# A change to a kernel

A Trainium2 kernel in raw Bass. Each change is traced through the code before it is run; then its result is given, and at the end why.

## The inputs

From the reference program:

~~~python
D_MODEL = 1024
BATCH = 1
SEQ = 1024
DEPTH = 1
GRID_W = 64
CTX_LEN = 256
N_MOD = 6
EPS = 1e-6
RW_HEAD_DIM = 64
RW_HEADS = (D_MODEL // 2) // RW_HEAD_DIM
RW_WIDTH = RW_HEADS * RW_HEAD_DIM
RW_DECAY_LORA = 64
RW_AAA_LORA = 64
RW_GATE_LORA = 128
RW_GN_EPS = 1e-5 * RW_HEAD_DIM
CONV_K = 3
HG_KEY_DIM = 64
HG_VAL_DIM = 64
HG_HEADS = (D_MODEL // 2) // HG_VAL_DIM
HG_KWIDTH = HG_HEADS * HG_KEY_DIM
HG_VWIDTH = HG_HEADS * HG_VAL_DIM
HG_CHUNK = 32
D_MIX = RW_WIDTH + HG_VWIDTH
IN_SPLITS = (RW_WIDTH, RW_WIDTH, RW_WIDTH, 2 * RW_DECAY_LORA, 2 * RW_AAA_LORA, RW_GATE_LORA,
             HG_KWIDTH, HG_KWIDTH, HG_KWIDTH, HG_VWIDTH, HG_VWIDTH)
P_IN = sum(IN_SPLITS)
N_EXPERTS = 64
N_GROUPS = 8
TOPK_GROUPS = 4
TOP_K = 8
D_EXPERT = D_MODEL // 4
D_SHARED = D_MODEL // 4
ROUTE_SCALE = 2.5
MOE_BLOCK = 256
CONV_WIDTH = 4
MIX_WIDTH = 2 * D_MODEL
ATT_HEAD_DIM = 64
ATT_WIDTH = MIX_WIDTH // 4
ATT_HEADS = ATT_WIDTH // ATT_HEAD_DIM
Q_BLOCK = 128
SSD_HEAD_DIM = 64
def setup_inputs(seed=0):
    out = dict(first_inputs(seed))
    for name, value in second_inputs(seed + 1).items():
        if name != "x":
            out[name + "_2"] = value
    return out
def setup_inputs(seed=0):
    import zlib
    import numpy as np
    out = dict(_drawn_inputs(seed))
    spreads = {}
    factors = {'rw_lnx_g': 2.978,
     'rw_lnx_b': 5.606,
     'hg_norm_g': 2.914,
     'q_norm_g_2': 8.0,
     'k_norm_g_2': 8.0,
     'ssd_conv_b_2': 3.518,
     'lru_b_a_2': 63.082,
     'lru_b_x_2': 29.348}
    for name, (base, spread) in spreads.items():
        noise = np.random.default_rng([zlib.crc32(name.encode()), seed]).standard_normal(out[name].shape)
        drawn = base * np.exp(spread * noise) if base else spread * noise
        out[name] = jnp.asarray(drawn.astype(out[name].dtype))
    for name, factor in factors.items():
        out[name] = (out[name] * factor).astype(out[name].dtype)
    return out
~~~

## The kernel

This version passes the check below. Parts that the changes do not touch are left out, as marked.

~~~python
from contextlib import ExitStack
import concourse.bass as bass
from concourse import mybir
import numpy as np
F32 = mybir.dt.float32
F32R = mybir.dt.float32r
BF16 = mybir.dt.bfloat16
I32 = mybir.dt.int32
U32 = mybir.dt.uint32
ALU = mybir.AluOpType
ACT = mybir.ActivationFunctionType
AX = mybir.AxisListType
P = 128
BANK = 512
D = 1024
KD = D // P
SEQ = 1024
CTX = 256
TOK = CTX + SEQ
GRID_W = 64
GRID_H = SEQ // GRID_W
HEAD = 64
HEADS = 8
WID = HEADS * HEAD
# ... lines 25 to 29 left out
HG_CHUNK = 32
# ... lines 31 to 40 left out
N_EXPERTS = 64
# ... lines 42 to 61 left out
def chunks(n, size=BANK):
# ... lines 63 to 73 left out
class Stage:
# ... lines 75 to 82 left out
    def sb(self, name, shape, dt=F32):
        return self.ctx.enter_context(self.nc.sbuf_tensor(f"{self.name}_{name}", shape, dt))
    def psum(self, name, shape):
        return self.ctx.enter_context(self.nc.psum_tensor(f"{self.name}_{name}", shape, F32))
# ... lines 87 to 98 left out
def constant_tiles(nc, ctx):
    def sb(name, shape):
        return ctx.enter_context(nc.sbuf_tensor(name, shape, F32))
# ... lines 102 to 128 left out
    for half in range(2):
        rows = slice(half * HEAD, (half + 1) * HEAD)
# ... lines 131 to 139 left out
        for half in range(2):
# ... lines 141 to 154 left out
def modulation(nc, consts, c, c_ctx, w_mod, b_mod, mods):
    GROUPS, APART, RING = 4, 32, 8
    PARTS = N_MOD * D // (GROUPS * BANK)
    with Stage(nc, "mod") as st:
# ... lines 159 to 161 left out
        bias, res = st.sb("bias", [P, PARTS, BANK]), st.sb("res", [P, PARTS, BANK])
# ... lines 163 to 167 left out
        def rows(g, n=2):
# ... lines 169 to 214 left out
def project_first(nc, consts, x, cx, mods, norm_g, w, par, rw, hg):
    HALF = TOK // 2
    WIDE = HALF + GRID_W
# ... lines 218 to 220 left out
    PER = len(kinds)
# ... lines 222 to 234 left out
    with Stage(nc, "front") as st:
# ... lines 236 to 291 left out
        def at(s, kind, lag=0):
# ... lines 293 to 305 left out
        def around(n):
            out = []
            top, rows, first = (CTX, 6, 0) if n < QT else (0, 10, 1)
# ... lines 309 to 431 left out
        def _(pe):
# ... lines 433 to 444 left out
            def product(s):
                kind = kinds[s % PER][0]
                if kind in ("k", "r", "v"):
                    first, size = 0, WIDE // 2
                else:
                    first, size = offset(s // PER * QT), HALF // 2
# ... lines 451 to 511 left out
        def _(act):
            def high(s):
                act.wait_ge(w_ready[s % 2], 16 * (s // 2 + 1))
                nc.scalar.copy(w_high[:, s % 2], wt[:, s % 2]).then_inc(w_rounded, 1)
            def norm(half):
                for j in range(NT + 1):
                    t = half * NT + j
                    if j < NT:
# ... lines 520 to 525 left out
                        nc.scalar.activation(ms[0:size, t % 2, 1:2], ms[0:size, t % 2, 0:1], ACT.Sqrt, scale=1.0 / D,
                                             bias=ms[0:size, t % 2, 3:4]).then_inc(rooted, 1)
# ... lines 528 to 537 left out
            def keys(n, d):
# ... lines 539 to 541 left out
                nc.scalar.activation(b(("kd0", "kd1")[d]), b(("sa0", "sa1")[d]), ACT.Identity, scale=cols[:, n % QT, KA:KA + 1],
                                     bias=cols[:, n % QT, OMKA:OMKA + 1]).then_inc(kd_made[d], 1)
            def factors(n, d):
# ... lines 545 to 550 left out
                nc.scalar.activation(b(inc), b(inc), ACT.Exp, scale=-C).then_inc(exps[d], 1)
# ... lines 552 to 561 left out
            for s in range(N):
# ... lines 563 to 574 left out
                elif kind == "ad":
                    nc.scalar.copy(two(b("ad")), src).then_inc(evicted, 1)
                elif kind == "gd":
                    nc.scalar.activation(two(b("gd")), src, ACT.Sigmoid).then_inc(evicted, 1)
                elif kind in ("k", "r", "v"):
# ... lines 580 to 582 left out
                    nc.scalar.copy(two(raw[:, j, :]), wide).then_inc(evicted, 1)
# ... lines 584 to 598 left out
                elif kind in ("ff", "fb"):
# ... lines 600 to 602 left out
                    nc.scalar.activation(two(hh(("kf0", "kf1")[d])), src, ACT.Sigmoid, scale=-1.0)
# ... lines 604 to 611 left out
                if kind == "k":
                    nc.scalar.activation(two(b("sw0")), take(n, 0), ACT.Sigmoid, bias=cols[:, i, W0:W0 + 1]).then_inc(aux_act, 1)
                elif kind == "r":
# ... lines 615 to 617 left out
                    nc.scalar.activation(two(b("sa0")), ready, ACT.Sigmoid, bias=cols[:, i, A0:A0 + 1]).then_inc(aux_act, 1)
# ... lines 619 to 621 left out
                elif kind == "v":
# ... lines 623 to 625 left out
                    nc.scalar.activation(b("sq"), b("sq"), ACT.Exp, scale=-0.5).then_inc(kk_rooted, 1)
                elif kind == "q":
# ... lines 628 to 630 left out
                    nc.scalar.activation(two(b("sw1")), ready, ACT.Sigmoid, bias=cols[:, i, W0 + 1:W0 + 2]).then_inc(aux_act, 1)
                elif kind == "ff":
                    nc.scalar.activation(two(b("sa1")), take(n, 4), ACT.Sigmoid, bias=cols[:, i, A0 + 1:A0 + 2]).then_inc(aux_act, 1)
                    keys(n, 1)
                    factors(n, 0)
                elif kind == "fb":
                    for d in range(2):
                        lf = hh(("lf0", "lf1")[d])
                        act.drain()
                        nc.scalar.activation(lf, lf, ACT.Ln, scale=lb[:, i, 3, d:d + 1], bias=lb[:, i, 2, d:d + 1]).then_inc(h_ln[d], 1)
# ... lines 641 to 643 left out
                    nc.scalar.copy(two(b("gt")), ready).then_inc(aux_act, 1)
# ... lines 645 to 650 left out
        def _(dve):
# ... lines 652 to 739 left out
            for j, size in enumerate((RW_CHUNK, HG_CHUNK)):
# ... lines 741 to 822 left out
        self.at = {}
        for n in range(units):
            for name in steps_of(n):
                self.at[n, name] = len(self.at) + 1
    def wait(self, eng, sem, n, name):
        if n >= 0:
            eng.wait_ge(sem, self.at[n, name])
def rwkv_mix(nc, consts, rw, par, mix):
    PAIRS = TILES // 2
    UNITS = 2 * PAIRS
# ... lines 833 to 843 stand in the diff
        at, cb, bkT, ck = (each(n, [P, 8, HEAD]) for n in ("at", "cb", "bkT", "ck"))
        T, TT, W = (each(n, [P, 8, HEAD]) for n in ("T", "TT", "W"))
        X = each("X", [P, 3, 8, HEAD])
        wu = each("wu", [P, 8, P])
        m, nn, q = (each(n, [P, 2, 4, HEAD]) for n in ("m", "n", "q"))
        yi = each("yi", [P, 2, 4, HEAD])
        S = each("S", [P, 2, 4, 2, HEAD])
        yacc = each("yacc", [P, LAT_TILES, P])
        res = each("res", [P, SEQ])
        stat = each("stat", [P, 4, 2 * LAT_TILES])
        bg = each("bg", [P, 2, SEQ])
        lnx = st.sb("lnx", [P, 2, QT])
        ps = [st.psum(f"ps{u}", [P, 4, BANK]) for u in range(2)]
        once = st.sem("once")
        loaded = [[st.sem(f"loaded{u}{z}") for z in range(2)] for u in range(2)]
        bg_loaded = [st.sem(f"bg_loaded{u}") for u in range(2)]
# ... lines 860 to 866 stand in the diff
            return n % PAIRS == PAIRS - 1
        def second(n):
            return n % PAIRS > PAIRS // 2
        def slots(n):
            out = ["turn", "prodb", "prodk", "zed", "t0"]
            for l in range(1, LEVELS + 1):
                out += [f"w{l}", f"t{l}"]
            out += ["wup", "mn"] + (["intra"] if latent(n) else []) + ["c0"] + (["query"] if latent(n) else []) + ["c1", "c2"]
# ... lines 875 to 878 left out
        def pe_steps(n):
            out = ["ta", "tb", "tk", "tv", "prodb", "prodk", "zed", "t0"]
            for l in range(1, LEVELS + 1):
                out += [f"w{l}"] + ([f"t{l}"] if l < LEVELS else []) + [f"tt{l}"]
# ... lines 883 to 885 left out
        def dve_steps(n):
            out = ["tb", "at", "cb", "bk", "ck"]
            for l in range(1, LEVELS + 1):
# ... lines 889 to 892 left out
        def act_steps(n):
            out = ["ta", "tk", "tv", "zed", "t0"] + [f"t{l}" for l in range(1, LEVELS)]
            return out + ["wup"] + (["y"] if latent(n) else []) + (["square", "root", "back"] if last(n) else [])
        def pool_steps(n):
            out = ["tt"] + [f"x{l}" for l in range(1, LEVELS + 1)]
            return out + (["y"] if second(n) else []) + (["gate"] if last(n) else [])
        PE, DV, AC, PO = (Counts(UNITS, f) for f in (pe_steps, dve_steps, act_steps, pool_steps))
# ... lines 900 to 916 left out
        def mask(k, rows=slice(0, P), es=slice(0, 4)):
            v = consts["rw_mask"][rows, k, es].rearrange("p e (o t) -> p e o t", o=1)
            return v.broadcast_to([v.shape[0], v.shape[1], 2, HEAD])
        def half(c):
            return slice(c * HEAD, (c + 1) * HEAD)
        def crosses(l):
            return tuple(sorted(set(SWAPPED[l - 1]) ^ set(SWAPPED[l])))
        def by_bank(across):
            return list(zip([e for e in range(4) if e not in across], across))
# ... lines 926 to 928 left out
        def pair_of_banks(b, bank):
            return b[:, bank:bank + 2, 0:4 * HEAD].rearrange("p f (i t) -> p f i t", i=2)
        def sides(tile, across):
            pattern = {(2, 3): "p (f i x) -> p f i x", (1, 3): "p (i f x) -> p f i x"}[across]
            return tile[:].rearrange("p k t -> p (k t)").rearrange(pattern, i=2, f=2)
        eye8 = over(consts["eye"][:, :], 8)
        @block.sync
        def _(sp):
            sp.dma_start(lnx[:, 0, :], column(par["lnx_g"])).then_inc(once, 16)
            sp.dma_start(lnx[:, 1, :], column(par["lnx_b"])).then_inc(once, 16)
            for n in range(UNITS):
                z = n % 2
                for u in range(2):
                    PE.wait(sp, products[u], n - 2, "prodk")
                    DV.wait(sp, by_vector[u], n - 2, "c2" if last(n - 2) else "c3")
                    rows = slice(group(n, u) * P, (group(n, u) + 1) * P)
                    for d in range(2):
                        tk = slice(first_tile(n, d) * P, first_tile(n, d) * P + 2 * P)
# ... lines 947 to 952 stand in the diff
                        if n > PAIRS:
                            sp.wait_ge(stored[u], 16)
                        for j, name in enumerate(("bonus", "gate")):
                            sp.dma_start(bg[u][:, j, :], rw[name][rows, :]).then_inc(bg_loaded[u], 16)
                if n == PAIRS + 1 or n == UNITS - 1:
                    g = 0 if n == PAIRS + 1 else 1
                    for u in range(2):
                        PO.wait(sp, by_pool[u], (g + 1) * PAIRS - 1, "gate")
                        r = slice((2 * u + g) * P, (2 * u + g + 1) * P)
                        sp.dma_start(mix[r, :], res[u][:, :]).then_inc(stored[u], 16)
# ... lines 963 to 965 left out
        def _(pe):
            def body(n, p, u, b):
                z = n % 2
                x = src[u][:, z]
                def crossed(bank, lhs, rhs, at_other, across):
                    for i, pair in enumerate(by_bank(across)):
                        for h in range(2):
                            for f, e in enumerate(pair):
                                for c in range(2):
                                    at = 1 - c if e in at_other else c
                                    k, to = 2 * e + h, (2 * i + h) * HEAD
                                    op = nc.tensor.matmul(b[half(1 - at if f else at), bank + f, to:to + HEAD],
# ... lines 978 to 998 stand in the diff
                        op.then_inc(products[u], 1)
                elif p in ("prodb", "prodk"):
                    j, bank = (2, 0) if p == "prodb" else (3, 2)
                    if p == "prodb":
                        AC.wait(pe, by_scalar[u], n, "ta")
                        DV.wait(pe, by_vector[u], n, "tb")
                    else:
                        AC.wait(pe, by_scalar[u], n, "tv")
                    for e in range(4):
                        for c in range(2):
                            tk = slice((e % 2) * P + c * HEAD, (e % 2) * P + (c + 1) * HEAD)
                            for h in range(2):
                                op = nc.tensor.matmul(b[half(c), bank + h, e * P:(e + 1) * P], x[half(h), j, e // 2, tk],
                                                      x[half(h), 0:2, e // 2, tk], start=True, stop=True)
                    op.then_inc(products[u], 1)
                elif p == "t0":
                    PO.wait(pe, by_pool[u], n, "tt")
                    DV.wait(pe, by_vector[u], n, "cb")
# ... lines 1017 to 1027 stand in the diff
                    PO.wait(pe, by_pool[u], n, f"x{l}")
                    AC.wait(pe, by_scalar[u], n, f"t{l - 1}")
                    crossed(0, X[u][:, l % 3], T[u], (), SWAPPED[l - 1]).then_inc(products[u], 1)
                elif p[0] == "t":
                    l = int(p[1])
                    DV.wait(pe, by_vector[u], n, f"w{l}")
                    if l < LEVELS:
                        crossed(0, TT[u], W[u], SWAPPED[l - 1], SWAPPED[l - 1]).then_inc(products[u], 1)
                    if l == 1:
                        AC.wait(pe, by_scalar[u], n, "zed")
                    crossed(2, W[u], TT[u], SWAPPED[l - 1], crosses(l)).then_inc(products[u], 1)
# ... lines 1039 to 1045 stand in the diff
                    for k in range(8):
                        h, e = k % 2, k // 2
                        for c in range(2):
                            nc.tensor.matmul(b[half(h), 1 + c, e * HEAD:(e + 1) * HEAD], wu[u][half(c), k, 0:HEAD],
                                             bT[u][half(c), e, half(h)], start=True, stop=True)
                    for k in range(8):
                        h, e = k % 2, k // 2
                        for c in range(2):
                            to = b[half(h), 1 + c, (4 + e) * HEAD:(5 + e) * HEAD]
                            nc.tensor.matmul(to, bT[u][half(c), e, half(h)], wu[u][half(c), k, HEAD:P], start=True, stop=False)
                            op = nc.tensor.matmul(to, kT[u][half(c), e, half(h)], vT[u][half(c), e, half(h)],
# ... lines 1057 to 1071 stand in the diff
                            op = nc.tensor.matmul(b[half(h), 2 + c, e * HEAD:(e + 1) * HEAD], wu[u][half(c), k, 0:HEAD],
                                                  cb[u][half(c), k, :], start=True, stop=True)
                    op.then_inc(products[u], 1)
                elif p[0] == "c":
                    s = int(p[1])
                    DV.wait(pe, by_vector[u], n, f"c{s - 1}" if s else "n")
                    for d in range(2):
                        t, c = chunk_of(s, d)
                        for h in range(2):
                            op = nc.tensor.matmul(b[half(h), 1, (2 * s + d) * HEAD:(2 * s + d + 1) * HEAD],
                                                  m[u][half(h), c, 2 * d + t, :], S[u][half(h), z, s, d, :], start=True, stop=True)
# ... lines 1083 to 1095 stand in the diff
                    DV.wait(pe, by_vector[u], n, "norm")
                    for t in range(LAT_TILES):
                        op = nc.tensor.transpose(b[:, t // 4, (t % 4) * P:(t % 4 + 1) * P], yacc[u][:, t, :], consts["ident"][:, :])
                    op.then_inc(products[u], 1)
            interleaved(body)
        @block.scalar
        def _(act):
            act.wait_ge(once, 32)
            def body(n, p, u, b):
                def to(out, in_, name):
                    PE.wait(act, products[u], n, name)
                    nc.scalar.copy(out, in_).then_inc(by_scalar[u], 1)
                if p == "turn":
                    to(az[u][:, :, 0:HEAD], b[:, 0, :].rearrange("t (k i) -> t k i", k=8), "ta")
                    to(kT[u][:].rearrange("t e k -> t (e k)"), b[:, 2, :], "tk")
                    to(vT[u][:].rearrange("t e k -> t (e k)"), b[:, 3, :], "tv")
                elif p in ("t0", "t1", "t2", "t3", "t4"):
# ... lines 1113 to 1124 stand in the diff
                    if n > PAIRS:
                        act.wait_ge(stored[u], 16)
                    nc.scalar.activation(res[u][:, :], yacc[u][:].rearrange("p t k -> p (t k)"), ACT.Square)\
                        .then_inc(by_scalar[u], 1)
                elif p == "root":
                    DV.wait(act, by_vector[u], n, "var")
                    nc.scalar.activation(stat[u][:, 2, :], stat[u][:, 1, :], ACT.Sqrt).then_inc(by_scalar[u], 1)
                elif p == "back":
# ... lines 1133 to 1140 stand in the diff
        def _(dve):
            def body(n, p, u, b):
                z = n % 2
                x = src[u][:, z]
                def heads(ap):
                    return ap.rearrange("p t (h v) -> p (t h) v", h=2)
                def masked(out, bank, side, k, step, name):
                    PE.wait(dve, products[u], n, step)
                    v = b[:, bank:bank + 2, :].rearrange("p h (e j t) -> p e h j t", e=4, j=2)[:, :, :, side, :]
                    nc.vector.tensor_tensor(combos(out[u][:]), v, mask(k), ALU.mult).then_inc(by_vector[u], 1)
                if p == "turn":
                    if n % PAIRS == 0:
                        PE.wait(dve, products[u], n - 2, "inter")
                        nc.vector.memset(S[u][:, z, 0], 0.0)
                    PE.wait(dve, products[u], n, "tb")
                    nc.vector.tensor_copy(bT[u][:].rearrange("t e k -> t (e k)"), b[:, 1, :]).then_inc(by_vector[u], 1)
                elif p == "prodb":
                    masked(at, 0, 0, MASK_AFTER, "prodb", "at")
                    masked(cb, 0, 1, MASK_FROM, "prodb", "cb")
                elif p == "prodk":
                    masked(bkT, 2, 0, MASK_AFTER, "prodk", "bk")
                    masked(ck, 2, 1, MASK_FROM, "prodk", "ck")
                elif p[0] == "w" and p != "wup":
                    PE.wait(dve, products[u], n, p)
                    nc.vector.tensor_tensor(sides(W[u], SWAPPED[int(p[1]) - 1]), pair_of_banks(b, 0),
                                            eye8, ALU.add)\
                        .then_inc(by_vector[u], 1)
                elif p[0] == "t" and p != "t0":
                    PE.wait(dve, products[u], n, "t" + p)
                    across = crosses(int(p[1]))
                    if across == (1, 2):
                        for f, es in enumerate(zip(*by_bank(across))):
                            op = nc.vector.tensor_copy(TT[u][:].rearrange("p k t -> p (k t)").rearrange("p (e x) -> p e x", e=4)[:, part(es)],
                                                       b[:, 2 + f, 0:4 * HEAD].rearrange("p (i t) -> p i t", i=2))
                        op.then_inc(by_vector[u], 1)
                    else:
# ... lines 1177 to 1183 stand in the diff
                        m[u][:], b[:, 1:3, 0:4 * HEAD].rearrange("p c (e t) -> p c e t", e=4),
                        eye8.rearrange("p (c e) t -> p c e t", c=2), ALU.add).then_inc(by_vector[u], 1)
                    nc.vector.tensor_tensor(
                        nn[u][:], b[:, 1:3, 4 * HEAD:].rearrange("p c (e t) -> p c e t", e=4),
                        tot[u][:, z].rearrange("p (e c o) -> p c e o", e=4, o=1).broadcast_to([P, 2, 4, HEAD]),
                        ALU.mult).then_inc(by_vector[u], 1)
                elif p == "query":
                    PE.wait(dve, products[u], n, p)
                    nc.vector.tensor_tensor(
                        q[u][:], x[:, 1].rearrange("p d (t c k) -> p c (d t) k", t=2, c=2),
                        b[:, 2:4, 0:4 * HEAD].rearrange("p c (e t) -> p c e t", e=4), ALU.add).then_inc(by_vector[u], 1)
                elif p[0] == "c":
                    s = int(p[1])
                    PE.wait(dve, products[u], n, p)
# ... lines 1198 to 1204 left out
                    op.then_inc(by_vector[u], 1)
                elif p == "inter":
                    PE.wait(dve, products[u], n, p)
                    if second(n):
                        PO.wait(dve, by_pool[u], n, "y")
                    for d in range(2):
                        t = first_tile(n, d) - CTX_TILES
                        op = nc.vector.tensor_tensor(
                            yacc[u][:, t:t + 2, :].rearrange("p t (h v) -> p h t v", h=2),
                            b[:, 2:4, 2 * d * HEAD:(2 * d + 2) * HEAD].rearrange("p h (t v) -> p h t v", t=2),
                            yi[u][:, :, 2 * d:2 * d + 2, :], ALU.add)
                    op.then_inc(by_vector[u], 1)
                elif p == "mean":
# ... lines 1218 to 1222 left out
                    nc.vector.tensor_tensor(heads(yacc[u][:]), heads(yacc[u][:]), last_of(stat[u][:, 0, :], HEAD), ALU.subtract)\
                        .then_inc(by_vector[u], 1)
                elif p == "var":
                    AC.wait(dve, by_scalar[u], n, "square")
                    nc.vector.tensor_reduce(stat[u][:, 1, :], res[u][:, :].rearrange("p (t v) -> p t v", v=HEAD), AX.X, ALU.add)
                    dve.drain()
                    nc.vector.tensor_scalar(stat[u][:, 1, :], stat[u][:, 1, :], 1.0 / HEAD, RW_GN_EPS, ALU.mult, ALU.add)\
                        .then_inc(by_vector[u], 1)
                elif p == "norm":
                    AC.wait(dve, by_scalar[u], n, "root")
                    nc.vector.reciprocal(stat[u][:, 3, :], stat[u][:, 2, :])
                    dve.drain()
                    nc.vector.tensor_tensor(heads(yacc[u][:]), heads(yacc[u][:]), last_of(stat[u][:, 3, :], HEAD), ALU.mult)\
                        .then_inc(by_vector[u], 1)
            interleaved(body)
        @block.gpsimd
        def _(pool):
            def body(n, p, u, b):
                def level(out, l):
                    return nc.gpsimd.tensor_tensor(combos(out), combos(at[u][:]), mask(MASK_LEVEL + l), ALU.mult)
                def first_level(to, at_rows, es):
                    pool.drain()
                    nc.gpsimd.tensor_tensor(combos(TT[u][:])[to, es], combos(at[u][:])[at_rows, es],
                                            mask(MASK_LEVEL, at_rows, es), ALU.mult)
                if p == "prodb":
                    DV.wait(pool, by_vector[u], n, "at")
                    DV.wait(pool, by_vector[u], n - 1, f"tt{LEVELS}")
                    PE.wait(pool, products[u], n - 1, "wup")
# ... lines 1251 to 1254 left out
                    nc.gpsimd.tensor_tensor(TT[u][:], TT[u][:], eye8, ALU.add).then_inc(by_pool[u], 1)
                    for l in range(1, 4):
                        level(X[u][:, l % 3], l).then_inc(by_pool[u], 1)
                elif p in ("w1", "w2"):
                    l = int(p[1]) + 3
                    PE.wait(pool, products[u], n, p)
                    level(X[u][:, l % 3], l).then_inc(by_pool[u], 1)
                elif p == "intra" and second(n):
                    AC.wait(pool, by_scalar[u], n, "y")
                    DV.wait(pool, by_vector[u], n - 1, "y")
                    for d in range(2):
                        t = first_tile(n, d) - CTX_TILES
                        v = yi[u][:, :, 2 * d:2 * d + 2, :]
                        op = nc.gpsimd.tensor_tensor(v, v, yacc[u][:, t:t + 2, :].rearrange("p t (h v) -> p h t v", h=2), ALU.add)
                    op.then_inc(by_pool[u], 1)
                elif p == "gate":
                    AC.wait(pool, by_scalar[u], n, "back")
                    pool.wait_ge(bg_loaded[u], 32 * (n // PAIRS + 1))
                    nc.gpsimd.tensor_tensor(res[u][:, :], res[u][:, :], bg[u][:, 0, :], ALU.add)
                    pool.drain()
                    nc.gpsimd.tensor_tensor(res[u][:, :], res[u][:, :], bg[u][:, 1, :], ALU.mult).then_inc(by_pool[u], 1)
            interleaved(body)
def hgrn_mix(nc, consts, hg, par, mix):
    NC = P // HG_CHUNK
    UNITS = 2 * TILES
# ... lines 1280 to 1295 left out
    event = {e: k for k, e in enumerate(events)}
    with Stage(nc, "hgmix") as st:
        src = [st.sb(f"src{d}", [P, 2, 4, QT, 2 * P]) for d in range(2)]
# ... lines 1299 to 1301 left out
        rows = st.sb("rows", [P, TILES, WID])
# ... lines 1303 to 1314 left out
        loaded = [[st.sem(f"loaded{d}{u}") for u in range(2)] for d in range(2)]
# ... lines 1316 to 1319 left out
        def half(h):
            return slice(h * HEAD, (h + 1) * HEAD)
# ... lines 1322 to 1331 left out
        def _(sp):
            def factors(r2, d):
                first = min(tile_of(4 * r2 + d), tile_of(4 * r2 + 2 + d)) * P
                tk = slice(first, first + 2 * P)
                for k, name in enumerate(("kh", "qs", "ks", "qc")):
                    if r2 or k == 0:
                        sp.dma_start(src[d][:, r2 % 2, k], hg[name][d, :, tk].rearrange("(j p) t -> p j t", p=P))\
                            .then_inc(loaded[d][r2 % 2], 16)
# ... lines 1340 to 1363 left out
        def _(pe):
            def turn(e):
# ... lines 1366 to 1369 left out
                else:
                    r2, d = n // 4, n % 2
                    pe.wait_ge(loaded[d][r2 % 2], 16 if r2 == 0 else 64 * ((r2 + 1) // 2) + (16 if r2 % 2 == 0 else 0))
# ... lines 1373 to 1387 left out
            def contributions(n):
# ... lines 1389 to 1392 left out
                for j in range(QT):
                    for w in range(NC):
                        tk = slice(w * HG_CHUNK, (w + 1) * HG_CHUNK)
                        for h in range(2):
                            at = slice(j * P + h * HEAD, j * P + (h + 1) * HEAD)
                            op = nc.tensor.matmul(kv[half(h), w, j * HEAD:(j + 1) * HEAD], kht[tk, n % 2, at], rows[tk, t, at],
# ... lines 1399 to 1446 left out
        def _(act):
            act.wait_ge(eps_made, 1)
            def output(n):
                if FIRST <= n < SECOND:
                    act.wait_ge(o_ready, n - FIRST + 1)
                    nc.scalar.copy(yacc[:, :, latent(n)], cells(po[:, :])).then_inc(o_copied, 1)
# ... lines 1453 to 1458 left out
            for k, (kind, n) in enumerate(events):
# ... lines 1460 to 1464 left out
                if kind == "i":
                    nc.scalar.copy(rows[:, n, :], turns[:, :]).then_inc(turns_read, 1)
                elif kind == "kh":
                    nc.scalar.copy(kht[:, n % 2, :], turns[:, :]).then_inc(turns_read, 1)
                else:
# ... lines 1470 to 1473 left out
                    nc.scalar.activation(sq[:, u], sq[:, u], ACT.Exp, scale=-0.5).then_inc(rooted, 1)
# ... lines 1475 to 1521 left out
def linear_tokens(nc, name, act, w, resid, out):
# ... lines 1523 to 1525 left out
    UNITS = LAT_TILES * U
    STEPS = 4
    with Stage(nc, name) as st:
# ... lines 1529 to 1571 left out
        def _(act_e):
            def factor(q):
# ... lines 1574 to 1576 left out
                nc.scalar.copy(a_high[:, q % 3], a[:]).then_inc(a_rounded, 1)
            factor(0)
            for k in range(KT):
                act_e.wait_ge(w_loaded[k % STEPS], 16 * (k // STEPS + 1))
                nc.scalar.copy(w_high[:, k], raw[:, k % STEPS, :]).then_inc(w_rounded, 1)
# ... lines 1582 to 1623 left out
def output_route(nc, consts, mix, w, resid, mods, norm_g, router_w, router_b, x1, yn, sh_w, tb, table):
# ... lines 1625 to 1628 left out
    with Stage(nc, "out1") as st:
        w_high, w_low = (st.sb(n, [P, KD, D], F32R) for n in ("w_high", "w_low"))
        raw, rows, h2, wgu = tb["raw"], tb["rows"], tb["h2"], tb["sh_wgu"]
# ... lines 1632 to 1634 left out
        gained, gain, scale, shift = (rows[:, j, :] for j in range(4))
        ms = st.sb("ms", [P, 2, 4])
        rw = st.sb("rw", [P, KD, N_EXPERTS])
# ... lines 1638 to 1643 left out
        before, base = st.sb("before", [P, P]), st.sb("base", [P, N_EXPERTS])
# ... lines 1645 to 1659 left out
        to, tok = tb["to"], tb["tok"]
# ... lines 1661 to 1940 left out
EXPERTS_AHEAD = 4
# ... lines 1942 to 1949 left out
def shared_expert(nc, consts, total, wdn, exp_w, yn, tb, table):
# ... lines 1951 to 1953 left out
    with Stage(nc, "shared") as st:
# ... lines 1955 to 1967 left out
        loaded, gu_ready, sg_ready, hid_ready, y_ready, y_used = (
            st.sem(n) for n in ("loaded", "gu_ready", "sg_ready", "hid_ready", "y_ready", "y_used"))
# ... lines 1970 to 1983 left out
                    sp.sem_inc(tb["loaded"][e], 16)
# ... lines 1985 to 2101 left out
def routed_experts(nc, consts, yn, tb, routed, total):
# ... lines 2103 to 2108 left out
    with Stage(nc, "routed") as st:
# ... lines 2110 to 2127 left out
        loaded = tb["loaded"]
# ... lines 2129 to 2151 left out
        def _(sp):
            def first(e, w):
# ... lines 2154 to 2198 left out
        def _(pe):
# ... lines 2200 to 2223 left out
            def body(j, b, r):
                first = isinstance(j, int) and j == 0
# ... lines 2226 to 2352 left out
def first_block(nc, consts, i, s):
    mods, mix, x1 = s["mods"], s["mix"], s["x1"]
    rw, hg = s["rw"], s["hg"]
# ... lines 2356 to 2364 left out
def moe_block(nc, consts, i, s):
    mods, x1 = s["mods"], s["x1"]
    with ExitStack() as ctx:
        def sb(name, shape, dt=F32):
            return ctx.enter_context(nc.sbuf_tensor("moe_" + name, shape, dt))
        tb = {"slots": sb("slots", [P, BLOCKS + 4, 2]), "owner": sb("owner", [1, BLOCKS + 1], I32),
              "done": sb("done", [1, N_EXPERTS], I32), "counts": sb("counts", [P, N_EXPERTS]), "tok": sb("tok", [P, LAT_TILES]),
              "to": sb("to", [P, LAT_TILES * TOP_K], U32),
              "sent": [ctx.enter_context(nc.semaphore(f"rows_sent{u}")) for u in range(IN_FLIGHT)],
              "placed": ctx.enter_context(nc.semaphore("rows_placed")), "xg": sb("xg", [P, 2, D + N_EXPERTS]),
              "idx": [sb(f"idx{b}", [P, 1], U32) for b in range(4)], "idx_made": ctx.enter_context(nc.semaphore("idx_made")),
              "gathered": [ctx.enter_context(nc.semaphore(f"gathered{u}")) for u in range(2)]}
# ... lines 2377 to 2383 left out
        tb["loaded"] = [ctx.enter_context(nc.semaphore(f"exp_loaded{w}")) for w in range(EXPERTS_AHEAD)]
# ... lines 2385 to 2409 left out
def attention(nc, consts, proj, at, mix, next_loads):
# ... lines 2411 to 2421 left out
    with Stage(nc, "attn") as st:
# ... lines 2423 to 2428 left out
        res = st.sb("res", [P, 2, SEQ])
        after = st.sb("after", [P, P])
# ... lines 2431 to 2583 left out
class SsdFirst:
    def __init__(self, nc, ctx):
        def sb(name, shape):
            return ctx.enter_context(nc.sbuf_tensor("ssd_" + name, shape, F32))
# ... lines 2588 to 2592 left out
        self.rows_loaded, self.x_loaded, self.z_loaded, self.da_loaded, self.small = (
            ctx.enter_context(nc.semaphore("ssd_" + n)) for n in ("rows_loaded0", "x_loaded0", "z_loaded0", "da_loaded", "small"))
# ... lines 2595 to 2634 left out
        px, py, pst = (st.psum(n, [P, 2, BANK]) for n in ("px", "py", "pst"))
# ... lines 2636 to 3293 left out
def second_block(nc, consts, i, s, out):
# ... lines 3295 to 3301 left out
    with ExitStack() as ctx:
        first = SsdFirst(nc, ctx)
# ... lines 3304 to 3308 left out
def two_blocks(nc, i, out):
    def dram(name, shape):
        return nc.dram_tensor(name, shape, F32, kind="Internal").ap()
    rw = {n: dram("rw_" + n, (2, WID, TOK)) for n in ("a", "r", "b", "k")}
# ... lines 3313 to 3356 left out
~~~

## The check

Each version is built for the chip and then run in the instruction-level simulator with its race detector on. The run must end, and the outputs must be finite and agree with the reference within bounds. A version can fail by a data race, a semaphore race, a deadlock, NaN or inf, wrong values, a read of memory that it has not written, or a refusal by the build. The simulator fills memory that was never written with NaN and refuses most reads of bytes that still belong to an earlier tile.

## Change 1, to the kernel above

~~~diff
--- before.py
+++ after.py
@@ -833,11 +833,12 @@
     MASK_AFTER, MASK_FROM, MASK_LEVEL = 0, 1, 2
     LEVELS = 5
     OFFSET = 11
-    SWAPPED = [(2, 3), (1, 3), (2, 3), (1, 3), (2, 3), ()]
+    SWAPPED = [(2, 3), (1, 3), (2, 3), (1, 3), (2, 3), (1, 3)]
+    ODD = SWAPPED[LEVELS]
     with Stage(nc, "rwmix") as st:
         def each(name, shape):
             return [st.sb(f"{name}{u}", shape) for u in range(2)]
-        src = each("src", [P, 2, 5, 2, 2 * P])
+        src = each("src", [P, 2, 6, 2, 2 * P])
         tot = each("tot", [P, 2, 8])
         az = each("az", [P, 8, P])
         bT, kT, vT = each("bT", [P, 4, P]), each("kT", [P, 4, P]), each("vT", [P, 4, P])
@@ -860,7 +861,7 @@
         stored = [st.sem(f"stored{u}") for u in range(2)]
         products, by_vector, by_scalar, by_pool = ([st.sem(f"{n}{u}") for u in range(2)]
                                                    for n in ("products", "by_vector", "by_scalar", "by_pool"))
-        LOADS = 10 + 2
+        LOADS = 10 + 6 + 2
         def latent(n):
             return n % PAIRS > 0
         def last(n):
@@ -947,6 +948,9 @@
                         for j, name in enumerate(("a", "r", "b", "k")):
                             sp.dma_start(src[u][:, z, j, d, :], rw[name][d, rows, tk]).then_inc(loaded[u][z], 16)
                         sp.dma_start(src[u][:, z, 4, d, :], rw["v"][rows, tk]).then_inc(loaded[u][z], 16)
+                        for to, first, size in ((0, 0, P), (P, P + HEAD, HEAD), (P + HEAD, P, HEAD)):
+                            sp.dma_start(src[u][:, z, 5, d, to:to + size], rw["a"][d, rows, tk.start + first:tk.start + first + size])\
+                                .then_inc(loaded[u][z], 16)
                         ch = slice(first_tile(n, d) * 2, first_tile(n, d) * 2 + 4)
                         sp.dma_start(tot[u][:, z, 4 * d:4 * d + 4], rw["tot"][d, rows, ch]).then_inc(loaded[u][z], 16)
                     if n % PAIRS == 2:
@@ -978,21 +982,14 @@
                                                           lhs[half(at), k, :], rhs[half(at), k, :] if rhs is not None else
                                                           consts["eye"][half(at), :], start=True, stop=True)
                     return op
-                def diag(bank, lhs, rhs, n_col=HEAD, per_bank=8):
-                    for k in range(8):
-                        for c in range(2):
-                            to = (k % per_bank) * n_col
-                            op = nc.tensor.matmul(b[half(c), bank + k // per_bank, to:to + n_col], lhs[half(c), k, :],
-                                                  rhs[half(c), k, :], start=True, stop=True)
-                    return op
                 if p == "turn":
                     pe.wait_ge(loaded[u][z], (n // 2 + 1) * (16 * LOADS))
-                    for j, name in ((0, "ta"), (2, "tb"), (3, "tk"), (4, "tv")):
-                        if j == 0:
+                    for j, name in ((5, "ta"), (2, "tb"), (3, "tk"), (4, "tv")):
+                        if j == 5:
                             DV.wait(pe, by_vector[u], n - 1, "norm" if last(n - 1) else "y" if latent(n - 1) else "c3")
                             if last(n - 1):
                                 AC.wait(pe, by_scalar[u], n - 1, "back")
-                        bank = (0, 0, 1, 2, 3)[j]
+                        bank = {5: 0, 2: 1, 3: 2, 4: 3}[j]
                         for e in range(4):
                             op = nc.tensor.transpose(b[:, bank, e * P:(e + 1) * P], x[:, j, e // 2, (e % 2) * P:(e % 2 + 1) * P],
                                                      consts["ident"][:, :])
@@ -1017,11 +1014,13 @@
                     crossed(0, TT[u], None, SWAPPED[0], SWAPPED[0]).then_inc(products[u], 1)
                 elif p == "zed":
                     DV.wait(pe, by_vector[u], n, "ck")
-                    for k in range(8):
-                        h, e = k % 2, k // 2
-                        for c in range(2):
-                            op = nc.tensor.matmul(b[half(c), 2, k * HEAD:(k + 1) * HEAD], bkT[u][half(c), k, :],
-                                                  vT[u][half(c), e, half(h)], start=True, stop=True)
+                    for i, pair in enumerate(by_bank(ODD)):
+                        for h in range(2):
+                            for f, e in enumerate(pair):
+                                for c in range(2):
+                                    to = (2 * i + h) * HEAD
+                                    op = nc.tensor.matmul(b[half(1 - c if f else c), 2 + f, to:to + HEAD], bkT[u][half(c), 2 * e + h, :],
+                                                          vT[u][half(c), e, half(h)], start=True, stop=True)
                     op.then_inc(products[u], 1)
                 elif p[0] == "w" and p != "wup":
                     l = int(p[1])
@@ -1039,7 +1038,14 @@
                 elif p == "wup":
                     DV.wait(pe, by_vector[u], n, f"tt{LEVELS}")
                     AC.wait(pe, by_scalar[u], n, f"t{LEVELS - 1}")
-                    diag(1, TT[u], az[u], P, 4).then_inc(products[u], 1)
+                    for i, pair in enumerate(by_bank(ODD)):
+                        for h in range(2):
+                            for f, e in enumerate(pair):
+                                for c in range(2):
+                                    at, k, to = 1 - c if f else c, 2 * e + h, (2 * i + h) * P
+                                    op = nc.tensor.matmul(b[half(c), 1 + f, to:to + P], TT[u][half(at), k, :], az[u][half(at), k, :],
+                                                          start=True, stop=True)
+                    op.then_inc(products[u], 1)
                 elif p == "mn":
                     DV.wait(pe, by_vector[u], n, "wup")
                     AC.wait(pe, by_scalar[u], n, "wup")
@@ -1057,15 +1063,23 @@
                                                   start=False, stop=True)
                     op.then_inc(products[u], 1)
                 elif p == "intra":
-                    for k in range(8):
-                        h, e = k % 2, k // 2
-                        for c in range(2):
-                            to = b[half(c), 0, (4 * h + e) * HEAD:(4 * h + e + 1) * HEAD]
-                            nc.tensor.matmul(to, cb[u][half(c), k, :], wu[u][half(c), k, HEAD:P], start=True, stop=False)
-                            op = nc.tensor.matmul(to, ck[u][half(c), k, :], vT[u][half(c), e, half(h)], start=False, stop=True)
+                    for i, pair in enumerate(by_bank(ODD)):
+                        for h in range(2):
+                            at = (2 * h + i) * HEAD
+                            for f, e in enumerate(pair):
+                                for c in range(2):
+                                    to = b[half(1 - c if f else c), 3 * f, at:at + HEAD]
+                                    nc.tensor.matmul(to, cb[u][half(c), 2 * e + h, :], wu[u][half(c), 2 * e + h, HEAD:P],
+                                                     start=True, stop=False)
+                            for f, e in enumerate(pair):
+                                for c in range(2):
+                                    to = b[half(1 - c if f else c), 3 * f, at:at + HEAD]
+                                    op = nc.tensor.matmul(to, ck[u][half(c), 2 * e + h, :], vT[u][half(c), e, half(h)],
+                                                          start=False, stop=True)
                     op.then_inc(products[u], 1)
                 elif p == "query":
                     DV.wait(pe, by_vector[u], n, "n")
+                    AC.wait(pe, by_scalar[u], n, "y")
                     for k in range(8):
                         h, e = k % 2, k // 2
                         for c in range(2):
@@ -1083,13 +1097,12 @@
                     op.then_inc(products[u], 1)
                 elif p == "inter":
                     DV.wait(pe, by_vector[u], n, "c2")
-                    AC.wait(pe, by_scalar[u], n, "y")
                     for s in range(4):
                         for d in range(2):
                             t, c = chunk_of(s, d)
                             e = 2 * d + t
                             for h in range(2):
-                                op = nc.tensor.matmul(b[half(c), 2 + h, e * HEAD:(e + 1) * HEAD], q[u][half(h), c, e, :],
+                                op = nc.tensor.matmul(b[half(1 - c if e in ODD else c), 2 + h, e * HEAD:(e + 1) * HEAD], q[u][half(h), c, e, :],
                                                       S[u][half(h), z, s, d, :], start=True, stop=True)
                     op.then_inc(products[u], 1)
                 elif p == "back":
@@ -1113,12 +1126,19 @@
                     l = max(int(p[1]), 1)
                     to(sides(T[u], SWAPPED[l - 1]), pair_of_banks(b, 0), p)
                 elif p == "zed":
-                    to(az[u][:, :, HEAD:P], b[:, 2, :].rearrange("p (k t) -> p k t", k=8), p)
+                    PE.wait(act, products[u], n, p)
+                    for f in range(2):
+                        op = nc.scalar.copy(az[u][:].rearrange("p (i f h) t -> p f i h t", f=2, h=2)[:, f, :, :, HEAD:P],
+                                            b[:, 2 + f, 0:4 * HEAD].rearrange("p (i h t) -> p i h t", i=2, h=2))
+                    op.then_inc(by_scalar[u], 1)
                 elif p == "wup":
-                    to(wu[u][:, 0:4, :].rearrange("p k t -> p (k t)"), b[:, 1, :], p)
+                    to(sides(wu[u], ODD)[:, 0], b[:, 1, :].rearrange("p (i x) -> p i x", i=2), p)
                 elif p == "intra":
                     PE.wait(act, products[u], n, p)
-                    nc.scalar.copy(yi[u][:].rearrange("p h e t -> p (h e t)"), b[:, 0, :]).then_inc(by_scalar[u], 1)
+                    for f in range(2):
+                        op = nc.scalar.copy(yi[u][:].rearrange("p h (i f) t -> p f h i t", f=2)[:, f],
+                                            b[:, 3 * f, 0:4 * HEAD].rearrange("p (h i t) -> p h i t", h=2, i=2))
+                    op.then_inc(by_scalar[u], 1)
                 elif p == "square":
                     DV.wait(act, by_vector[u], n, "mean")
                     PO.wait(act, by_pool[u], n - PAIRS, "gate")
@@ -1133,8 +1153,12 @@
                     PE.wait(act, products[u], n, "back")
                     g = group(n, u)
                     for k in range(2):
-                        op = nc.scalar.activation(res[u][:, k * BANK:(k + 1) * BANK], b[:, k, :], ACT.Identity,
-                                                  bias=lnx[:, 1, g:g + 1], scale=lnx[:, 0, g:g + 1])
+                        out = res[u][:, k * BANK:(k + 1) * BANK].rearrange("p (t f c x) -> p f c t x", t=2, f=2, c=2)
+                        in_ = b[:, k, :].rearrange("p (t f c x) -> p f c t x", t=2, f=2, c=2)
+                        for f in range(2):
+                            for c in range(2):
+                                op = nc.scalar.activation(out[:, f, c], in_[:, f, 1 - c if f else c], ACT.Identity,
+                                                          bias=lnx[:, 1, g:g + 1], scale=lnx[:, 0, g:g + 1])
                     op.then_inc(by_scalar[u], 1)
             interleaved(body)
         @block.vector
@@ -1177,7 +1201,7 @@
                         nc.vector.tensor_copy(sides(TT[u], across), pair_of_banks(b, 2)).then_inc(by_vector[u], 1)
                 elif p == "wup":
                     PE.wait(dve, products[u], n, p)
-                    nc.vector.tensor_copy(wu[u][:, 4:8, :].rearrange("p k t -> p (k t)"), b[:, 2, :]).then_inc(by_vector[u], 1)
+                    nc.vector.tensor_copy(sides(wu[u], ODD)[:, 1], b[:, 2, :].rearrange("p (i x) -> p i x", i=2)).then_inc(by_vector[u], 1)
                 elif p == "mn":
                     PE.wait(dve, products[u], n, p)
                     nc.vector.tensor_tensor(
~~~

### Trace

1. Hunks in order.
- SWAPPED[5] becomes (1,3), named ODD; `src` gains slot 5.
- LOADS becomes 18.
- Three more DMAs per d fill slot 5 from `rw["a"]`.
- `diag` goes; "turn" takes "ta" from slot 5.
- PE "zed": banks 2 and 3. "wup": banks 1 and 2, new row halves.
- "intra": banks 0 and 3. "query" gains a wait on scalar "y". "inter" loses it and swaps output halves for odd e.
- ACT: "zed", "wup", "intra" and "back" re-indexed. DVE: "wup" re-indexed.

2. Load counts. Per d there are 4 + 1 + 3 + 1 = 9 DMAs, so 18 for a unit, and `LOADS = 10 + 6 + 2` is 18. The PE wait is 288 for n = 0, 1 and 576 for n = 2, 3. Slot 5 of z is refilled for n only after "prodk" of n-2, later on PE than the transposes that read it. Columns 0..127 come straight, 128..191 from 192..255, 192..255 from 128..191, so all 256 are written before "ta".

3. Space. `src` is 2·6·2·256·4 = 24576 bytes per u. The other printed tiles come to 63808 per u, so both give 176768, plus 32 for `lnx`. Against about 208 KiB some 36 KB remains for constants, whose sizes are left out. Growth is 8192 bytes.

4. Does the last level leave TT as "wup" expects? `crosses(5)` is (2,3) xor (1,3) = (1,2). PE "t5" runs `crossed(2, W[u], TT[u], SWAPPED[l - 1], crosses(l))`: e=2 enters swapped and leaves straight, e=1 enters straight and leaves swapped, e=3 stays swapped, e=0 stays straight. Result: 1 and 3 swapped. On DVE, across (1,2) takes the two-copy branch, not `sides`, whose table has no (1,2); levels 1 to 4 also give (1,2), so `part` serves the same arguments.

5. The operands of "wup". `by_bank((1,3))` gives (0,1),(2,3), so e = 2i+f. az columns 0..63 come from slot 5, whose odd tiles have their chunks exchanged; transposed, chunk c of odd e lies on half 1-c. Columns 64..127 come from "zed": `half(1 - c if f else c)`, bank 2+f, column (2i+h)·64. ACT views az as "(i f h)", k = 4i+2f+h = 2e+h, matching. In "wup" `at` is 1-c for odd e for both TT and az, output on half(c): wu is straight, as "mn" and "intra" need. The copies use `sides(wu[u], ODD)[:, f]`, [P,2,256], against a bank split "(i x)" with x = 256, where (2i+h)·128 lands. Shapes match.

6. Is bank 3 free at "zed"? PE waits for DVE "ck", after both `masked` reads of banks 2 and 3; the tv copy was awaited before "prodk". ACT then reads banks 2 and 3; of the PE steps that follow, "t0", "w1" and the first half of "t1" use banks 0 and 1. The next write to 2 and 3 follows `if l == 1: AC.wait(pe, by_scalar[u], n, "zed")`. The increment sits on the second ACT copy; the Trainium skill's PSUM page states ScalarE's queue is strict FIFO, so the first is not behind it.

7. Row tiles. The Trainium skill's PSUM page says unordered writes from different row tiles of one tiling mode into one bank × quadrant collide. In "zed" bank 2 has rows c to half c, bank 3 rows c to half 1-c. In "wup" bank 1 has c to c and bank 2 has 1-c to c. In "intra" bank 0 has c to c and bank 3 c to 1-c. In "inter" bank 2+h is fed only by rows half(h), whatever output half. Each bank half has one row tile per step, and successive steps on a bank have a DVE or ACT wait between them.

8. Accumulation in "intra". Could a start clear an open group? For fixed i, h the four starts hit (bank 0, half 0), (bank 0, half 1), (bank 3, half 1), (bank 3, half 0): four separate zero regions. The four accumulating matmuls follow before the next h. No bits are lost.

9. Moving the "y" wait. "intra" now fills bank 3, read by ACT, and "query" writes banks 2 and 3. `AC.wait(pe, by_scalar[u], n, "y")` now precedes those matmuls. Is "inter" left bare? It follows "query" on PE in every latent unit, the same units where "intra" exists, so the wait has already passed. Bank 3 before "intra": its last reader is DVE "tt5", awaited at "wup"; bank 0's are DVE "w5" and ACT "t4", earlier or awaited. During "mn" and "c0" DVE uses banks 1 and 2 only. ACT reaches its "intra" copy after PE "intra", which needs nothing later, so no cycle appears.

10. Do yi and yacc agree? yi from bank 3f, "(h i t)" at (2h+i)·64, goes to `p h (i f) t` at e = 2i+f: odd e swapped. "inter" swaps the same e. `yacc[:, t:t+2]` receives e = 2d, 2d+1. The body of `first_tile` is left out; the second-half rule n % 5 > 2 fits aligned pairs (p=1: 0 and 3, p=2: 1 and 2, p=3: 2 and 1, p=4: 3 and 0), so odd e is an odd tile both times and Pool adds like rows. Statistics run along the free dimension per token, indifferent to the swap.

11. "back". Tile t lands at bank t//4, column (t%4)·128. The view "(t f c x)" gives tile 2t+f, halves c, x = 64. For f=1, out c takes in 1-c, undoing the exchange before gate and store. Eight activations cover 1024 columns, the increment on the last.

12. Names. `at` becomes local to the PE body; no printed PE line reads the outer list `at[u]` there, and `crossed` binds its own. `diag` has no printed caller left. Patterns have at most three free dimensions; matmul outputs stay 64 or 128 columns within a bank.

13. Weighing. Data layout, bank use and counts close on printed lines. The riskiest new access is bank 3 under "intra", read by ACT while "query" would write it; the moved "y" wait closes it. What remains open is left-out constants and `part`. The forecast is a pass.

Verdict before the run: it passes the check (chance of passing: 88 in 100).

### Result

The version passed the check. It also gave the right result on a Trainium2 chip.

## Why change 1 passed

A near version failed with a data race:

~~~text
PsumBankConflict: PSUM bank conflict (core 0): PE WRITE(rwmix_ps1) and the earlier Activation READ(rwmix_ps1) both use PSUM bank 7, partitions 0-31, and nothing orders them: the earlier instruction is Activation instruction #520 and engine PE is only synchronized with Activation instructions through #518.
Prior Instruction I-17236 : ACT TensorCopy out=[dt.float32@rwmix_yi1_set+64:[[512, 128], [128, 4], [1, 64]]] in=[dt.float32@rwmix_ps1_set+1792:[[2048, 128], [1, 256]]]  update:S[rwmix_by_scalar1]++1
[cut]
~~~

From that version to this one:

~~~diff
--- before.py
+++ after.py
@@ -1069,10 +1069,10 @@
                             for f, e in enumerate(pair):
                                 for c in range(2):
-                                    to = b[half(1 - c if f else c), 3 * f, at + 4 * HEAD * f:at + 4 * HEAD * f + HEAD]
+                                    to = b[half(1 - c if f else c), 3 * f, at:at + HEAD]
                                     nc.tensor.matmul(to, cb[u][half(c), 2 * e + h, :], wu[u][half(c), 2 * e + h, HEAD:P],
                                                      start=True, stop=False)
                             for f, e in enumerate(pair):
                                 for c in range(2):
-                                    to = b[half(1 - c if f else c), 3 * f, at + 4 * HEAD * f:at + 4 * HEAD * f + HEAD]
+                                    to = b[half(1 - c if f else c), 3 * f, at:at + HEAD]
                                     op = nc.tensor.matmul(to, ck[u][half(c), 2 * e + h, :], vT[u][half(c), e, half(h)],
                                                           start=False, stop=True)
@@ -1080,4 +1080,5 @@
                 elif p == "query":
                     DV.wait(pe, by_vector[u], n, "n")
+                    AC.wait(pe, by_scalar[u], n, "y")
                     for k in range(8):
                         h, e = k % 2, k // 2
@@ -1097,5 +1098,4 @@
                 elif p == "inter":
                     DV.wait(pe, by_vector[u], n, "c2")
-                    AC.wait(pe, by_scalar[u], n, "y")
                     for s in range(4):
                         for d in range(2):
@@ -1138,5 +1138,5 @@
                     for f in range(2):
                         op = nc.scalar.copy(yi[u][:].rearrange("p h (i f) t -> p f h i t", f=2)[:, f],
-                                            b[:, 3 * f, 4 * HEAD * f:4 * HEAD * (f + 1)].rearrange("p (h i t) -> p h i t", h=2, i=2))
+                                            b[:, 3 * f, 0:4 * HEAD].rearrange("p (h i t) -> p h i t", h=2, i=2))
                     op.then_inc(by_scalar[u], 1)
                 elif p == "square":
~~~

The weak place is PSUM bank 3 between "intra" and "query". "intra" now writes banks 0 and 3 (`3 * f`), ACT copies both into `yi`, and "query" then writes `b[half(h), 2 + c, ...]`, so bank 3 whenever c = 1. The wait on DVE "n" in "query" says nothing about the ACT copies of "intra". What orders the pair is `AC.wait(pe, by_scalar[u], n, "y")`, now at the head of "query". Its increment sits on the second copy, the one that reads bank 3.

The near version kept that wait in "inter", which comes after "query" on PE. Its message gives an ACT read at `rwmix_ps1_set+1792`, which is 3·512+256: bank 3 of `ps1`, chip bank 7. The read is the second `yi` copy, with the `by_scalar1` increment. The PE write is not named; likely it is the k = 0, c = 1 matmul of "query", whose output on `half(0)` covers partitions 0 to 63 and so the 0-31 of the message. That matmul writes columns 0 to 63, while the read starts at column 256, so disjoint columns did not help.

The deciding rule is that two engines may not use one bank and quadrant unordered, whatever the columns. The message states the conflict by bank and partitions, and the Trainium skill's PSUM page gives the same rule. "inter" needs no wait of its own because it follows "query" on the in-order PE stream.

The trace in hindsight. The forecast was right. Step 9 decided it: it asked what holds bank 3 under "intra" and closed it with the "y" wait ahead of the "query" matmuls, the very line the near version lacked. Step 10 rested on the left-out body of `first_tile` and guessed the pairs of tiles; step 4 rested on the left-out `part`; step 9 took the DVE bank of "c0" and the place of "inter" from partly left-out lines. The result settles those doubts for this kernel, and also step 3's open space for constants, since the version built and gave agreeing values.

To carry over. When a change moves a matmul's output into another PSUM bank, find the next writer of that bank on PE and check that it waits for the new reader on the other engine; disjoint columns in the same bank and quadrant do not count.
